# A change to a kernel

A Trainium2 kernel in raw Bass. Each change is traced through the code before it is run; then its result is given, and at the end why.

## The inputs

From the reference program:

~~~python
D_MODEL = 1024
BATCH = 1
SEQ = 256
DEPTH = 2
N_EVEN = (DEPTH + 1) // 2
N_ODD = DEPTH // 2
EPS = 1e-6
ATTN_WIDTH = D_MODEL // 2
CONV_WIDTH = D_MODEL // 2
DA_HEADS = 4
DA_HEAD_DIM = ATTN_WIDTH // (2 * DA_HEADS)
DA_V_DIM = 2 * DA_HEAD_DIM
Q_BLOCK = 128
CONV_KERNEL = 31
CONV_GROUPS = 8
AB_IN_WIDTH = 3 * ATTN_WIDTH + 2 * CONV_WIDTH
HGRN_HEADS = 8
HGRN_KDIM = D_MODEL // HGRN_HEADS
HGRN_VDIM = D_MODEL // HGRN_HEADS
HGRN_CHUNK = 32
HGRN_IN_WIDTH = 4 * D_MODEL
FFN_DENSE = 2816
N_EXPERTS = 8
TOP_K = 2
FFN_EXPERT = 3584
kernel_name = 'hybrid_diffattn_conformer_hgrn2_moe'
_drawn_inputs = setup_inputs
def setup_inputs(seed: int = 0) -> dict:
    key = jax.random.key(seed)
    ks = jax.random.split(key, 22)
    def normal(k, shape, scale):
        return jax.random.normal(k, shape, jnp.float32) * scale
    def gain(k, shape):
        return 1.0 + normal(k, shape, 0.02)
    return {
        'x': normal(ks[0], (BATCH, SEQ, D_MODEL), 1.0),
        'mix_norm': gain(ks[1], (DEPTH, D_MODEL)),
        'ffn_norm': gain(ks[2], (DEPTH, D_MODEL)),
        'ab_w_in': normal(ks[3], (N_EVEN, D_MODEL, AB_IN_WIDTH), D_MODEL ** -0.5),
        'ab_w_out': normal(ks[4], (N_EVEN, ATTN_WIDTH + CONV_WIDTH, D_MODEL), (ATTN_WIDTH + CONV_WIDTH) ** -0.5),
        'da_q_gain': gain(ks[5], (N_EVEN, DA_HEAD_DIM)),
        'da_k_gain': gain(ks[6], (N_EVEN, DA_HEAD_DIM)),
        'da_lambda': normal(ks[7], (N_EVEN, 4, DA_HEAD_DIM), 0.1),
        'da_subln': gain(ks[8], (N_EVEN, DA_V_DIM)),
        'conv_dw': normal(ks[9], (N_EVEN, CONV_KERNEL, CONV_WIDTH), CONV_KERNEL ** -0.5),
        'conv_dw_bias': normal(ks[10], (N_EVEN, CONV_WIDTH), 0.01),
        'conv_gn_gain': gain(ks[11], (N_EVEN, CONV_WIDTH)),
        'conv_gn_bias': normal(ks[12], (N_EVEN, CONV_WIDTH), 0.01),
        'hgrn_w_in': normal(ks[13], (N_ODD, D_MODEL, HGRN_IN_WIDTH), D_MODEL ** -0.5),
        'hgrn_lb_logits': normal(ks[14], (N_ODD, HGRN_HEADS * HGRN_KDIM), 0.5),
        'hgrn_norm': gain(ks[15], (N_ODD, D_MODEL)),
        'hgrn_w_out': normal(ks[16], (N_ODD, D_MODEL, D_MODEL), D_MODEL ** -0.5),
        'ffn_w_in': normal(ks[17], (N_EVEN, D_MODEL, 2 * FFN_DENSE), D_MODEL ** -0.5),
        'ffn_w_out': normal(ks[18], (N_EVEN, FFN_DENSE, D_MODEL), FFN_DENSE ** -0.5),
        'moe_router': normal(ks[19], (N_ODD, D_MODEL, N_EXPERTS), D_MODEL ** -0.5),
        'moe_w_in': normal(ks[20], (N_ODD, N_EXPERTS, D_MODEL, 2 * FFN_EXPERT), D_MODEL ** -0.5),
        'moe_w_out': normal(ks[21], (N_ODD, N_EXPERTS, FFN_EXPERT, D_MODEL), FFN_EXPERT ** -0.5),
    }
def setup_inputs(seed=0):
    import zlib
    import numpy as np
    out = dict(_drawn_inputs(seed))
    spreads = {}
    factors = {'da_k_gain': 9.224,
     'conv_dw_bias': 3.763,
     'conv_gn_gain': 13.393,
     'conv_gn_bias': 26.574,
     'hgrn_norm': 28.762,
     'da_subln': 6.353,
     'ffn_norm': 6.685}
    for name, (base, spread) in spreads.items():
        noise = np.random.default_rng([zlib.crc32(name.encode()), seed]).standard_normal(out[name].shape)
        drawn = base * np.exp(spread * noise) if base else spread * noise
        out[name] = __import__('jax').numpy.asarray(drawn.astype(out[name].dtype))
    for name, factor in factors.items():
        out[name] = (out[name] * factor).astype(out[name].dtype)
    return out
~~~

## The kernel

This version passes the check below. Parts that the changes do not touch are left out, as marked.

~~~python
import math
from contextlib import ExitStack
import concourse.bass as bass
from concourse import mybir
ALU = mybir.AluOpType
ACT = mybir.ActivationFunctionType
AX = mybir.AxisListType
F32 = mybir.dt.float32
F32R = mybir.dt.float32r
BF16 = mybir.dt.bfloat16
I8 = mybir.dt.int8
I32 = mybir.dt.int32
P = 128
T = 256
TT = T // P
D = 1024
KC = D // P
UC = 256
UNIT = KC * UC
OC = UNIT // D
R = 6
S = 3
POOL_FROM, POOL_TO = 3, 13
EPS = 1e-6
HEADS = 4
HD = 64
TAPS = 31
PE_TAPS = 6
# ... lines 29 to 34 left out
U_AB_OUT, N_OUT = 10, 4
U_FFN = 14
FFN_STEPS = 11
U_HG_IN, N_HG_IN = U_FFN + 3 * FFN_STEPS, 16
U_HG_OUT = U_HG_IN + N_HG_IN
U_MOE = U_HG_OUT + N_OUT
# ... lines 41 to 43 left out
HG_ORDER = [1024 + 256 * i for i in range(4)] + [256 * i for i in range(4)] \
    + [3072 + 256 * i for i in range(3)] + [2048 + 256 * i for i in range(4)] + [3072 + 256 * 3]
C_MIX, C_FFN, C_HN, C_LB, C_DWB, C_GG, C_GB, C_SUB, C_QG, C_KG = 0, 16, 32, 40, 48, 52, 56, 60, 61, 62
N_PAR = 63
# ... lines 48 to 53 stand in the diff
        def sb(name, shape, dt=F32):
            return ctx.enter_context(nc.sbuf_tensor(name, shape, dt))
        def sem(name):
            return ctx.enter_context(nc.semaphore(name))
        bank = ctx.enter_context(nc.psum_tensor("bank", [P, 8, 512], F32))
        raw = sb("raw", [P, R, UNIT])
        w_h = sb("w_h", [P, S, UNIT], F32R)
        w_l = sb("w_l", [P, S, UNIT], F32R)
        x = sb("x", [P, TT, D])
        xn = sb("xn", [P, TT, D])
        h_h = sb("h_h", [P, KC, T], F32R)
        h_l = sb("h_l", [P, KC, T], F32R)
        ident = sb("ident", [P, P])
        ones = sb("ones", [P, P])
        mean_all = sb("mean_all", [P, P])
        mean_64 = sb("mean_64", [P, P])
        before = sb("before", [P, P])
        slot_no = sb("slot_no", [P, 2, P])
        expert_no = sb("expert_no", [P, NE])
# ... lines 73 to 79 stand in the diff
        flag = sb("flag", [P, 1], I32)
        warm = sb("warm", [P, 16])
        ident_h = sb("ident_h", [P, P], BF16)
        span = sb("span", [P, 5, 2, P], F32R)
        lmask = sb("lmask", [P, 7, P], I8)
        def phase(items):
            made = []
            with ExitStack() as inner:
                for n, shape, dt in items:
                    made.append(inner.enter_context(nc.sbuf_tensor(n, shape, dt)))
            return made
        (par_rows, dw_rows, lam_rows, lam_prod, lam, ident_b, mask_b, conv_in, conv_y, sig, q_raw, sq, rs, q_t, k_t, v_n,
         p_0, p_1, w_t, smx, nmx, ssum, rsum) = phase([
            ("par_rows", [P, P], F32), ("dw_rows", [P, P], F32), ("lam_rows", [P, 4, HD], F32), ("lam_prod", [P, 2, HD], F32),
            ("lam", [P, 8], F32), ("ident_b", [P, P], BF16), ("mask_b", [P, P], BF16),
            ("conv_in", [P, 4, TAPS - 1 + T], F32), ("conv_y", [P, 4, T], F32),
            ("sig", [P, 512], F32), ("q_raw", [P, 4, 512], F32), ("sq", [P, 2, 512], F32), ("rs", [P, 2, 512], F32),
            ("q_t", [P, HEADS, T], F32), ("k_t", [P, HEADS, T], F32), ("v_n", [P, TT, 512], F32),
            ("p_0", [P, 2, HEADS, P], F32), ("p_1", [P, 2, HEADS, T], F32), ("w_t", [P, HEADS, 384], F32),
# ... lines 99 to 102 left out
        key_t, qry_t, val_n, lf_h, lf_l, att, dq, dk, decay, lb = phase([
            ("key_t", [P, HH, T], F32), ("qry_t", [P, HH, T], F32), ("val_n", [P, TT, D], F32),
            ("lf_h", [P, TT, D], F32R), ("lf_l", [P, TT, D], F32R), ("att", [P, HH, 3, P], F32),
            ("dq", [P, 2, 512], F32), ("dk", [P, 2, 512], F32), ("decay", [P, 2, 512], F32), ("lb", [P, 5, HH], F32)])
        (gain_row, x_g, x_b, logit_t, logit, pick, rank, comb, sel, scat, hs_h, hs_l, m_silu, m_act, ma_h, ma_l,
         y_h, y_l) = phase([
            ("gain_row", [P, D], F32), ("x_g", [P, TT, D], F32), ("x_b", [P, 3, TT, D], BF16), ("logit_t", [NE, T], F32),
# ... lines 110 to 112 left out
            ("sel", [P, 2, P], BF16), ("scat", [P, T], F32R),
            ("hs_h", [P, KC, P], F32R), ("hs_l", [P, KC, P], F32R), ("m_silu", [P, UC], F32), ("m_act", [P, UC], F32),
            ("ma_h", [P, 2, UC], F32R), ("ma_l", [P, 2, UC], F32R), ("y_h", [P, D], F32R), ("y_l", [P, D], F32R)])
        diag = w_t[:].rearrange("p h (a t) -> p (h a) t", t=P)
        gate_t = xn[:].rearrange("p a (b t) -> p (a b) t", t=T)
# ... lines 118 to 124 left out
        w_in = [sem(f"w_in{i}") for i in range(R)]
        w_high, w_used = sem("w_high"), sem("w_used")
        w_low, w_low_pool = sem("w_low"), sem("w_low_pool")
        x_in, par_in, lam_in, rout_in, gain_in = sem("x_in"), sem("par_in"), sem("lam_in"), sem("rout_in"), sem("gain_in")
# ... lines 129 to 135 stand in the diff
        qk_raw, qk_sq, qk_ms, qk_ln, qk_rs, q_n, v_cp = (sem(k) for k in "qk_raw qk_sq qk_ms qk_ln qk_rs q_n v_cp".split())
        s_sc, s_mx, s_nm, s_ex, s_rc, s_p0, s_w = (sem(k) for k in "s_sc s_mx s_nm s_ex s_rc s_p0 s_w".split())
        a_t, a_wt, a_o, a_sq, a_ms, a_ln, a_rs, a_of, a_h, a_l = (sem(f"a_{k}") for k in "t wt o sq ms ln rs of h l".split())
        g_m, g_c, g_sq, g_v, g_ln, g_rs, g_n, g_s, g_h, g_l = (sem(f"g_{k}") for k in "m c sq v ln rs n s h l".split())
        f_silu, f_mul, f_high, f_low = (sem(f"f_{k}") for k in "silu mul high low".split())
        hg_ev, hg_d, hg_ln, hg_t, hg_h, hg_l, hg_gg, hg_z = (sem(f"hg_{k}") for k in "ev d ln t h l gg z".split())
        hd, hd_cp, sp_d, sp_e, sp_m, sp_k, sp_s, sp_c0, sp_c1 = (sem(k) for k in "hd hd_cp sp_d sp_e sp_m sp_k sp_s sp_c0 sp_c1".split())
        o_o, o_sq, o_ms, o_ln, o_rs, o_n, o_g, o_h, o_l = (sem(f"o_{k}") for k in "o sq ms ln rs n g h l".split())
        r_high, r_low, r_lt, r_lc, r_lg, r_d, r_e, r_rank, r_flag = (sem(f"r_{k}") for k in "high low lt lc lg d e rank flag".split())
        x_gain, x_part = sem("x_gain"), sem("x_part")
        m_sel, m_gat, m_pt, m_scat, m_hh, m_hl = (sem(f"m_{k}") for k in "sel gat pt scat hh hl".split())
        m_si, m_mul, m_t, m_ah, m_al, m_yh, m_yl, m_sc, m_add = (sem(f"m_{k}") for k in "si mul t ah al yh yl sc add".split())
        stored = sem("stored")
        n_const = {}
        def in_cols(w):
            return w.rearrange("(c p) f -> p c f", p=P)
        def out_rows(w):
            return w.rearrange("(s c p) d -> s p c d", p=P, c=OC)
# ... lines 154 to 181 left out
        def split_high(act, u0, rounds=0):
            act.wait_ge(w_in[u0 % R], 16 * (u0 // R + 1) + 16 * rounds)
            if u0 >= S:
                act.wait_ge(w_used, u0 - S + 1 + R * rounds)
            act.activation(w_h[:, u0 % S, :], raw[:, u0 % R, :], ACT.Copy).then_inc(w_high, 1)
        def split_low(eng, u0, rounds=0):
            eng.wait_ge(w_high, u0 + 1 + R * rounds)
            eng.tensor_tensor(w_l[:, u0 % S, :], raw[:, u0 % R, :], w_h[:, u0 % S, :],
                              ALU.subtract).then_inc(w_low_pool if POOL_FROM <= u0 < POOL_TO else w_low, 1)
# ... lines 191 to 196 left out
        def _(pool):
            made = [0]
            def step(ins):
                made[0] += 1
                ins.then_inc(const, 1)
                pool.wait_ge(const, made[0])
            def select(view, pattern, base, cm, op=ALU.is_ge, fill=0.0):
                step(pool.affine_select(out=view, in_=view, compare_op=op, fill=fill, base=base, pattern=pattern,
# ... lines 205 to 210 stand in the diff
            with nc.allow_non_contiguous_dma(reason="small parameters, loaded once"):
                param_rows(pool, par_in_pool, (A["conv_dw_bias"], C_DWB), (A["conv_gn_gain"], C_GG), (A["conv_gn_bias"], C_GB))
                pool.dma_start(lam_rows[:], A["da_lambda"].rearrange("o a b -> o (a b)").to_broadcast([P, 4 * HD])).then_inc(lam_in, 16)
# ... lines 214 to 236 left out
            for u in range(POOL_FROM, POOL_TO):
                if u == POOL_TO - 1:
                    pool.wait_ge(par_cp, 2)
                    for c in range(2):
                        for k in range(PE_TAPS):
                            col = (TAPS - PE_TAPS + k) * 4 + 2 + c
                            pool.tensor_scalar(diag[:, c * PE_TAPS + k, :], ident[:], dw[:, col:col + 1], None, ALU.mult).then_inc(c_diag, 1)
# ... lines 244 to 261 left out
            def gate_gain(heads):
                for h in heads:
                    pool.tensor_scalar(gate_t[:, h, :], gate_t[:, h, :], par[:, C_HN + h:C_HN + h + 1], None,
                                       ALU.mult).then_inc(hg_gg, 1)
# ... lines 266 to 269 left out
            for g in range(GROUPS):
# ... lines 271 to 275 left out
                for li in range(2):
                    if 2 * p + li < 7:
                        h = LEVELS[2 * p + li]
                        ins = pool.tensor_tensor(half_of(level_of(dk, g, li), h, 0), half_of(k, h, 0),
                                                 half_of(level_of(decay, g, li), h, 0), ALU.mult)
                    elif tt == 0:
                        ins = pool.tensor_tensor(level_of(dk, g, li), k, level_of(decay, g, li), ALU.mult)
                ins.then_inc(sp_k, 1)
            pool.wait_ge(hg_ev, 20)
            gate_gain((HH - 2, HH - 1))
            pool.wait_ge(o_ms, 4)
# ... lines 287 to 293 stand in the diff
                    pool.wait_ge(x_part, 2 * part + tt + 1)
                    dst = x_g[:, tt, :] if part == 0 else x_b[:, 2, tt, :]
                    pool.tensor_tensor(dst, x_g[:, tt, :], x_b[:, part, tt, :], ALU.subtract).then_inc(x_gain, 1)
        @block.sync
        def _(sp):
            for tt in range(TT):
                sp.dma_start(x[:, tt, :], A["x"][0, tt * P:(tt + 1) * P, :]).then_inc(x_in, 16)
            sp.wait_ge(const, n_const["rows"])
            with nc.allow_non_contiguous_dma(reason="small parameters, loaded once"):
                sp.dma_start(dw_rows[0:TAPS * 4, :], A["conv_dw"].rearrange("o k (c p) -> (o k c) p", p=P)).then_inc(par_in, 16)
                param_rows(sp, par_in, (A["ffn_norm"], C_FFN), (A["hgrn_norm"], C_HN), (A["hgrn_lb_logits"], C_LB))
            for i in range(N_AB_IN):
                load(sp, U_AB_IN + i, as_in, ab_in[:, :, AB_ORDER[i]:AB_ORDER[i] + UC])
            for i in range(N_OUT):
                load(sp, U_AB_OUT + i, as_out, ab_out[i])
# ... lines 309 to 345 left out
            def moe_round(r):
                u = U_MOE + r * NE * MOE_UNITS
# ... lines 348 to 350 left out
            moe_a(U_MOE, 0, 0, 0)
            moe_b(U_MOE + 1, 0, 0, 0)
            moe_a(U_MOE + 2, 0, 1, 0)
# ... lines 354 to 359 left out
                sp.wait_ge(m_add, over * (4 * (NE + 1)) + (4 * NE + 3 + 2 * tt))
                sp.dma_start(out[0, tt * P:(tt + 1) * P, :], x[:, tt, :]).then_inc(stored, 16)
            sp.wait_ge(stored, 16 * TT)
# ... lines 363 to 372 stand in the diff
                    b = j if n == 3 else 4 + j
                    for c in range(2):
# ... lines 375 to 390 stand in the diff
            dve.wait_ge(par_t, 2)
            dve.tensor_copy(dw[:], bank[:, 1, 0:P]).then_inc(par_cp, 1)
            dve.wait_ge(par_cp, 2)
            dve.tensor_scalar(par[:, C_SUB:C_SUB + 1], par[:, C_SUB:C_SUB + 1], 1.0 - LAM_INIT, None, ALU.mult).then_inc(sub_g, 1)
            norm_low(0, C_MIX)
            split_low(dve, 1)
            split_low(dve, 2)
            dve.wait_ge(lam_in, 16)
            for i in range(2):
                dve.tensor_tensor(lam_prod[:, i, :], lam_rows[:, 2 * i, :], lam_rows[:, 2 * i + 1, :], ALU.mult).then_inc(lam_d, 1)
            dve.wait_ge(lam_d, 2)
            dve.tensor_reduce(lam[:, 0:2], lam_prod[:], AX.X, ALU.add).then_inc(lam_d, 1)
            def conv_value(i):
                dve.wait_ge(c_s, i + 1)
                dve.tensor_tensor(conv_in[:, 2 * i:2 * i + 2, TAPS - 1:], bank[:, 0, :].rearrange("p (a t) -> p a t", a=2),
                                  sig[:].rearrange("p (a t) -> p a t", a=2), ALU.mult).then_inc(c_g, 1)
            def conv_taps(i, first, end):
                if first == 0:
                    dve.wait_ge(c_g, i + 1)
                    for c in (2 * i, 2 * i + 1):
                        dve.tensor_scalar(conv_y[:, c, :], conv_in[:, c, 0:T], dw[:, c:c + 1], par[:, C_DWB + c:C_DWB + c + 1],
                                          ALU.mult, ALU.add).then_inc(c_y, 1)
                    first = 1
                with dve.Fori(first, end) as k:
                    for c in (0, 1):
                        ch = 2 * i + c
                        dve.wait_ge(c_y, k * 2 + (2 * TAPS * i + c - 1))
                        dve.scalar_tensor_tensor(out=conv_y[:, ch, :], in0=conv_in[:, ch, bass.ds(k, T)],
                                                 scalar=dw[:, bass.ds(k * 4 + ch, 1)], in1=conv_y[:, ch, :],
                                                 op0=ALU.mult, op1=ALU.add).then_inc(c_y, 1)
            def qk_norm(i):
                dst, col = (q_t, C_QG) if i < 2 else (k_t, C_KG)
                dve.wait_ge(qk_rs, i + 1)
                dve.scalar_tensor_tensor(out=dst[:, 2 * (i % 2):2 * (i % 2) + 2, :],
                                         in0=q_raw[:, i, :].rearrange("p (a t) -> p a t", a=2), scalar=par[:, col:col + 1],
                                         in1=rs[:, i % 2, :].rearrange("p (a t) -> p a t", a=2),
                                         op0=ALU.mult, op1=ALU.mult).then_inc(q_n, 1)
            dve.wait_ge(const, n_const["early"])
# ... lines 429 to 441 left out
            dve.tensor_scalar(lam[:, 5:6], lam[:, 4:5], -LAM_INIT, None, ALU.add).then_inc(lam_d, 1)
            def row_max(b):
# ... lines 444 to 448 left out
                dve.tensor_scalar(nmx[:, idx:idx + n], smx[:, idx:idx + n], -HD ** -0.5, None, ALU.mult).then_inc(s_nm, 1)
            def weights(qt, pr):
# ... lines 451 to 454 left out
                dve.tensor_scalar(rsum[:, 8 * qt + 4:8 * qt + 8], rsum[:, 8 * qt + 4:8 * qt + 8], lam[:, 5:6], None, ALU.mult).then_inc(s_rc, 1)
                dve.wait_ge(s_rc, 2 * qt + 2)
                for h in range(HEADS):
                    dve.wait_ge(s_p0, 4 * qt + h + 1)
                    dve.scalar_tensor_tensor(out=pr[:, 0, h, :], in0=pr[:, 1, h, :], scalar=rsum[:, 8 * qt + 4 + h:8 * qt + 5 + h],
                                             in1=pr[:, 0, h, :], op0=ALU.mult, op1=ALU.add).then_inc(s_w, 1)
# ... lines 461 to 473 left out
            dve.tensor_tensor(conv_y[:, 2:4, :], bank[:, 0, :].rearrange("p (a t) -> p a t", a=2), conv_y[:, 2:4, :],
                              ALU.add).then_inc(c_sum, 1)
# ... lines 476 to 478 left out
            for b in range(2):
                dve.wait_ge(a_rs, b + 1)
                dve.scalar_tensor_tensor(out=q_raw[:, b, :], in0=bank[:, 6 + b, :], scalar=par[:, C_SUB:C_SUB + 1], in1=rs[:, b, :],
                                         op0=ALU.mult, op1=ALU.mult).then_inc(a_of, 1)
# ... lines 483 to 490 left out
            for b in range(2):
                dve.wait_ge(g_rs, b + 1)
                v = conv_y[:, 2 * b:2 * b + 2, :]
                dve.tensor_tensor(v, v, rs[:, b, :].rearrange("p (a t) -> p a t", a=2), ALU.mult).then_inc(g_n, 1)
            for b in range(2):
                dve.wait_ge(g_h, b + 1)
                dve.tensor_tensor(h_l[:, 4 + 2 * b:6 + 2 * b, :], conv_y[:, 2 * b:2 * b + 2, :], h_h[:, 4 + 2 * b:6 + 2 * b, :],
# ... lines 498 to 509 stand in the diff
                if s0:
                    dve.wait_ge(f_low, j2 + s0)
                dve.tensor_tensor(act_f[:], silu_g[:], bank[:, 2 + par_s, :], ALU.mult).then_inc(f_mul, 1)
            def ffn_low(s0, j2, par_s):
                dve.wait_ge(f_high, j2 + (s0 + 1))
                dve.tensor_tensor(act_l[:, par_s, :], act_f[:], act_h[:, par_s, :], ALU.subtract).then_inc(f_low, 1)
            def ffn_step(s0, j, par_s, last=False):
# ... lines 517 to 524 stand in the diff
            with dve.Fori(0, 4) as j:
# ... lines 526 to 535 stand in the diff
            dve.wait_ge(lb_d, 3)
            dve.tensor_tensor(lb[:, 3, :], lb[:, 1, :], lb[:, 2, :], ALU.mult).then_inc(lb_d, 1)
            dve.wait_ge(lb_d, 4)
            dve.tensor_tensor(lb[:, 0, :], lb[:, 3, :], lb[:, 3, :], ALU.subtract).then_inc(lb_d, 1)
            dve.wait_ge(lb_d, 5)
            dve.tensor_scalar(lb[:, 4, :], lb[:, 0, :], -1.0, 1.0, ALU.mult, ALU.add).then_inc(lb_d, 1)
# ... lines 542 to 544 left out
            for i in range(N_HG_IN - 1):
                if i < 4:
                    dve.wait_ge(hg_ev, 2 * i + 2)
                    for h in (2 * i, 2 * i + 1):
                        dve.tensor_scalar(log_f[:, h, :], log_f[:, h, :], lb[:, 4, h:h + 1], lb[:, 0, h:h + 1],
                                          ALU.mult, ALU.add).then_inc(hg_z, 1)
                        dve.tensor_scalar(key_t[:, h, :], key_t[:, h, :], lb[:, 4, h:h + 1], None, ALU.mult).then_inc(hg_d, 1)
                    dve.wait_ge(hg_z, 2 * i + 4)
                    dve.tensor_scalar(log_f[:, 2 * i:2 * i + 2, :], log_f[:, 2 * i:2 * i + 2, :], 1.2e-38, None, ALU.max).then_inc(hg_d, 1)
                split_low(dve, U_HG_IN + i + 3)
                if i == 13:
                    for q in range(4):
                        tt, hq = q // 2, q % 2
                        dve.wait_ge(hg_h, q + 1)
                        v = slice(hq * 512, (hq + 1) * 512)
                        dve.tensor_tensor(lf_l[:, tt, v], bank[:, 2 + q, :], lf_h[:, tt, v], ALU.subtract).then_inc(hg_l, 1)
            for q in range(4):
                tt, hq = q // 2, q % 2
                dve.wait_ge(hd, q + 1)
                dve.tensor_tensor(att[:, 4 * hq:4 * hq + 4, 2 * tt, :], bank[:, 2 + q, :].rearrange("p (h t) -> p h t", h=4),
                                  ident[:].unsqueeze(1).to_broadcast([P, 4, P]), ALU.mult).then_inc(hd_cp, 1)
# ... lines 566 to 596 left out
            dve.wait_ge(const, n_const["all"])
# ... lines 598 to 611 left out
            for j in range(4):
                dve.wait_ge(o_rs, j + 1)
                dve.tensor_tensor(o_nrm(j), bank[:, O_BANK[j], :], o_inv(j), ALU.mult).then_inc(o_n, 1)
                if j >= 1:
                    hg_low(j - 1)
                if j == 3:
                    split_low(dve, U_HG_OUT + 2)
                    dve.wait_ge(hg_gg, HH)
                dve.wait_ge(o_n, j + 1)
# ... lines 621 to 632 stand in the diff
                ins.then_inc(r_d, 1)
                dve.wait_ge(r_d, done[0])
            def wide(v):
                return v.unsqueeze(2).to_broadcast([P, TT, NE])
            ordr = expert_no[:].unsqueeze(1).to_broadcast([P, TT, NE])
            dve.wait_ge(r_lt, 1)
            dve.tensor_copy(logit_t[:], bank[0:NE, 4, 0:T]).then_inc(r_lc, 1)
            dve.wait_ge(r_lg, 1)
            step(dve.tensor_copy(logit[:, 0, :, :], bank[:, 5, 0:TT * NE].rearrange("p (a e) -> p a e", a=TT)))
            for k in range(2):
# ... lines 643 to 645 left out
                step(dve.tensor_tensor(logit[:, 2, :, :], logit[:, 1, :, :], ordr, ALU.mult))
                step(dve.tensor_reduce(pick[:, 2 + k, :], logit[:, 2, :, :], AX.X, ALU.max))
                step(dve.tensor_tensor(sl, ordr, wide(pick[:, 2 + k, :]), ALU.is_equal))
                if k == 0:
                    step(dve.scalar_tensor_tensor(out=logit[:, 3, :, :], in0=sl, scalar=-3.0e38, in1=src, op0=ALU.mult, op1=ALU.add))
            step(dve.tensor_tensor(pick[:, 4, :], pick[:, 1, :], pick[:, 0, :], ALU.subtract))
            n_const["exp"] = done[0]
            step(dve.tensor_tensor(logit[:, 6, :, :], logit[:, 4, :, :], logit[:, 5, :, :], ALU.add))
            n_const["sel"] = done[0]
            dve.wait_ge(r_e, 1)
            step(dve.tensor_scalar(pick[:, 6, :], pick[:, 5, :], 1.0, None, ALU.add))
# ... lines 657 to 672 left out
            def residual_part(e, tt, n):
                for half in range(2):
                    dve.wait_ge(m_sc, n * 4 + (2 * tt + half + 1))
                    v = x[:, tt, half * 512:(half + 1) * 512]
                    dve.scalar_tensor_tensor(out=v, in0=bank[:, 5 + half, :], scalar=comb[:, bass.ds(e + tt * (NE + 1), 1)], in1=v,
                                             op0=ALU.mult, op1=ALU.add).then_inc(m_add, 1)
# ... lines 679 to 683 left out
            def moe_mul(g, b):
                dve.wait_ge(m_si, g + 1)
                dve.tensor_tensor(m_act[:], m_silu[:], bank[:, b, UC:2 * UC], ALU.mult).then_inc(m_mul, 1)
# ... lines 687 to 697 left out
            def moe_round(r):
# ... lines 699 to 712 left out
                with dve.Fori(0, NE) as e:
# ... lines 714 to 732 left out
                    split_low(dve, u + 42, q)
                    split_low(dve, u + 43, q)
# ... lines 735 to 738 left out
                    split_low(dve, u + 44, q)
# ... lines 740 to 746 left out
        def _(act):
            act.wait_ge(const, n_const["rows"])
            with nc.allow_non_contiguous_dma(reason="small parameters, loaded once"):
                param_rows(act, par_in, (A["mix_norm"], C_MIX), (A["da_subln"], C_SUB))
                for c in (0, 1):
                    act.dma_start(par_rows[C_QG:C_QG + 1, c * HD:(c + 1) * HD], A["da_q_gain"]).then_inc(par_in, 16)
                    act.dma_start(par_rows[C_KG:C_KG + 1, c * HD:(c + 1) * HD], A["da_k_gain"]).then_inc(par_in, 16)
            tables = [0]
# ... lines 755 to 774 stand in the diff
                for j in range(4):
                    act.wait_ge(n_t, 4 * n + j + 1)
                    b = j if n == 3 else 4 + j
                    for c in range(2):
                        act.activation(h_h[:, 2 * j + c, :], bank[:, b, c * T:(c + 1) * T], ACT.Copy,
                                       scale=par[:, col + 2 * j + c:col + 2 * j + c + 1]).then_inc(n_high, 1)
            def inv_rms(n, count, src, dst, ready, ln, rs_sem, before=None):
                for i in range(n, n + count):
                    act.wait_ge(ready, i + 1)
                    if before is not None and before(i):
                        act.wait_ge(*before(i))
                    act.activation(dst(i), src(i), ACT.Ln, bias=eps[:]).then_inc(ln, 1)
                for i in range(n, n + count):
# ... lines 788 to 796 stand in the diff
                inv_rms(i, 2, lambda i: bank[:, 6 + i % 2, :], lambda i: rs[:, i % 2, :], qk_ms, qk_ln, qk_rs,
                        lambda i: (q_n, i - 1) if i >= 2 else None)
            def values(u):
                act.activation(v_n[:, :, (u - 8) * UC:(u - 7) * UC], bank[:, u % 2, :].rearrange("p (a f) -> p a f", a=TT),
                               ACT.Copy).then_inc(v_cp, 1)
            for u in range(N_AB_IN - 1):
                act.wait_ge(w_used, u + 1)
                if u in (1, 3):
                    if u == 3:
                        act.wait_ge(c_g, 1)
                    act.activation(sig[:], bank[:, 1, :], ACT.Sigmoid).then_inc(c_s, 1)
                if 4 <= u < 8:
# ... lines 809 to 812 left out
                    act.activation(sq[:, i % 2, :], bank[:, u % 2, :], ACT.Square).then_inc(qk_sq, 1)
# ... lines 814 to 819 left out
            act.activation(lam[:, 2:4], lam[:, 0:2], ACT.Exp).then_inc(lam_e, 1)
            def numerators(b):
                act.wait_ge(s_nm, b + 1)
                n = 4 if b < 2 else 2
                for g in range(n):
# ... lines 825 to 828 left out
                    act.activation(dst, bank[:, 2 + b, g * w:(g + 1) * w], ACT.Exp, scale=HD ** -0.5,
                                   bias=nmx[:, idx:idx + 1], accum_out=ssum[:, idx:idx + 1]).then_inc(s_ex, 1)
            def scaled(qt, pr):
                act.wait_ge(s_rc, 2 * qt + 1)
                for h in range(HEADS):
                    act.activation(pr[:, 0, h, :], pr[:, 0, h, :], ACT.Copy,
                                   scale=rsum[:, 8 * qt + h:8 * qt + h + 1]).then_inc(s_p0, 1)
# ... lines 836 to 841 left out
            act.wait_ge(w_used, N_AB_IN)
# ... lines 843 to 849 left out
            for b in range(2):
                act.wait_ge(a_o, b + 1)
                act.activation(sq[:, b, :], bank[:, 6 + b, :], ACT.Square).then_inc(a_sq, 1)
            inv_rms(0, 2, lambda b: bank[:, b, :], lambda b: rs[:, b, :], a_ms, a_ln, a_rs, lambda b: (q_n, 4))
# ... lines 854 to 856 left out
            table(ACT.Ln)
            for b in range(2):
                act.wait_ge(g_c, b + 1)
                act.wait_ge(a_ms, b + 1)
                act.activation(sq[:, b, :].rearrange("p (a t) -> p a t", a=2), conv_y[:, 2 * b:2 * b + 2, :], ACT.Square).then_inc(g_sq, 1)
            inv_rms(0, 2, lambda b: bank[:, 2 + b, :], lambda b: rs[:, b, :], g_v, g_ln, g_rs, lambda b: (a_of, b + 1))
            table(ACT.Silu)
            for b in range(2):
                act.wait_ge(g_n, b + 1)
                for c in (2 * b, 2 * b + 1):
                    act.activation(conv_y[:, c, :], conv_y[:, c, :], ACT.Silu, scale=par[:, C_GG + c:C_GG + c + 1],
                                   bias=par[:, C_GB + c:C_GB + c + 1]).then_inc(g_s, 1)
                act.wait_ge(g_s, 2 * b + 2)
                act.activation(h_h[:, 4 + 2 * b:6 + 2 * b, :], conv_y[:, 2 * b:2 * b + 2, :], ACT.Copy).then_inc(g_h, 1)
            act.wait_ge(rout_in, 16)
            act.activation(router_h[:], router[:], ACT.Copy).then_inc(r_high, 1)
# ... lines 873 to 881 stand in the diff
                    act.wait_ge(f_mul, s0 + j2)
                act.activation(silu_g[:], bank[:, s_par, :], ACT.Silu).then_inc(f_silu, 1)
            def ffn_high(s0, j2, s_par):
                act.wait_ge(f_mul, s0 + j2 + 1)
                if s0 >= 2:
                    act.wait_ge(w_used, U_FFN + 3 * s0 - 1 + (j2 * 3))
# ... lines 888 to 904 left out
                    split_high(act, U_FFN + 11 + 3 * k, j)
            ffn_gate(10, 0, 0, U_FFN + 30)
            split_high(act, U_FFN + 33)
# ... lines 908 to 916 stand in the diff
                act.wait_ge(w_used, U_HG_IN + i + 1)
                src = bank[:, (U_HG_IN + i) % 2, :].rearrange("p (a t) -> p a t", a=2)
                c = 2 * (i % 4)
                if i < 4:
                    act.activation(log_f[:, c:c + 2, :], src, ACT.Sigmoid).then_inc(hg_ev, 1)
                    act.activation(key_t[:, c:c + 2, :], src, ACT.Sigmoid, scale=-1.0).then_inc(hg_ev, 1)
                elif i < 8:
                    act.activation(qry_t[:, c:c + 2, :], src, ACT.Silu).then_inc(hg_ev, 1)
                elif i < 11:
                    if i == 8:
                        act.wait_ge(n_t, 12)
# ... lines 928 to 930 left out
                split_high(act, U_HG_IN + i + 3)
                if i == 11:
                    for q in range(4):
                        act.wait_ge(hg_d, 3 * 4)
                        act.activation(log_f[:, 2 * q:2 * q + 2, :], log_f[:, 2 * q:2 * q + 2, :], ACT.Ln).then_inc(hg_ln, 1)
# ... lines 936 to 940 left out
            for g in range(GROUPS):
# ... lines 942 to 945 left out
                act.activation(decay[:, g % 2, :], bank[:, (0, 1, 6)[g % 3], :], ACT.Exp).then_inc(sp_e, 1)
            table(ACT.Ln)
            for j in range(4):
                act.wait_ge(o_o, j + 1)
                act.activation(o_sqs(j), bank[:, O_BANK[j], :], ACT.Square).then_inc(o_sq, 1)
            inv_rms(0, 4, lambda j: bank[:, 2 + j, :], o_inv, o_ms, o_ln, o_rs)
            table(ACT.Silu)
            act.wait_ge(w_used, U_HG_OUT)
            for j in range(4):
                if j == 3:
                    act.activation(gate_t[:, HH - 2:HH, :], bank[:, 2, :].rearrange("p (a t) -> p a t", a=2), ACT.Silu).then_inc(hg_ev, 1)
                    split_high(act, U_HG_OUT + 2)
                act.wait_ge(o_g, j + 1)
                act.activation(h_h[:, 2 * j:2 * j + 2, :], o_nrm(j).rearrange("p (a t) -> p a t", a=2), ACT.Copy).then_inc(o_h, 1)
# ... lines 960 to 967 stand in the diff
                    act.activation(x_b[:, part, tt, :], x_g[:, tt, :], ACT.Copy).then_inc(x_part, 1)
            act.wait_ge(r_d, n_const["exp"])
            act.activation(pick[:, 5, :], pick[:, 4, :], ACT.Exp).then_inc(r_e, 1)
# ... lines 971 to 974 left out
            def moe_gate(g, first, b_par, b_used):
                act.wait_ge(w_used, b_used)
                if not first:
# ... lines 978 to 988 left out
            def moe_round(r):
                u = U_MOE + r * NE * MOE_UNITS
# ... lines 991 to 994 left out
                with act.Fori(0, NE) as e:
# ... lines 996 to 998 left out
                    act.wait_ge(w_used, e * MOE_UNITS + (u + 2))
# ... lines 1000 to 1008 left out
                    act.activation(scat[:], bank[:, 7, 0:T], ACT.Copy).then_inc(m_scat, 1)
# ... lines 1010 to 1016 left out
                    act.wait_ge(w_used, e * MOE_UNITS + (u + 42))
# ... lines 1018 to 1026 left out
        def _(pe):
            def three(o, a_high, a_low, b_high, b_low, start, stop):
                pe.matmul(o, a_high, b_high, start=start, stop=False, skip_group_check=True)
                pe.matmul(o, a_high, b_low, start=False, stop=False, skip_group_check=True)
                return pe.matmul(o, a_low, b_high, start=False, stop=stop, skip_group_check=True)
            def keep_warm(n, b):
                for _ in range(n):
                    pe.matmul(bank[:, b, :].rearrange("p (a t) -> p a t", a=4), ident_h[:],
                              ident_h[:].unsqueeze(1).to_broadcast([P, 4, P]), start=True, stop=True)
            def unit_to_features(u0, b, rounds=0, norm=None):
                wait_split(pe, u0, rounds)
                wh, wl = as_in(w_h, u0 % S), as_in(w_l, u0 % S)
                for mch in range(2):
                    f = slice(mch * P, (mch + 1) * P)
                    for c in range(KC):
                        if norm is not None and mch == 0:
                            pe.wait_ge(n_low, KC * norm + c + 1)
                        last = three(bank[:, b, mch * T:(mch + 1) * T], wh[:, c, f], wl[:, c, f], h_h[:, c, :], h_l[:, c, :],
                                     c == 0, c == KC - 1)
                last.then_inc(w_used, 1)
            def unit_to_tokens(u0, b, midway=None):
                wait_split(pe, u0)
                wh, wl = as_in(w_h, u0 % S), as_in(w_l, u0 % S)
                for tt in range(TT):
                    if tt == 1 and midway is not None:
                        midway()
                    t = slice(tt * P, (tt + 1) * P)
                    for c in range(KC):
                        last = three(bank[:, b, tt * UC:(tt + 1) * UC], h_h[:, c, t], h_l[:, c, t], wh[:, c, :], wl[:, c, :],
                                     c == 0, c == KC - 1)
                last.then_inc(w_used, 1)
# ... lines 1058 to 1084 stand in the diff
            pe.wait_ge(par_in_pool, 16 * 3)
            pe.transpose(bank[:, 0, 0:P], par_rows[:], ident[:]).then_inc(par_t, 1)
            pe.transpose(bank[:, 1, 0:P], dw_rows[:], ident[:]).then_inc(par_t, 1)
            pe.wait_ge(par_cp, 2)
            free = {2: (c_g, 1), 3: (c_s, 1), 4: (c_g, 2), 5: (c_s, 2), 6: (qk_sq, 1), 7: (qk_sq, 2), 8: (qk_sq, 3), 9: (qk_sq, 4)}
            def qk_mean(i):
# ... lines 1091 to 1093 left out
                pe.matmul(bank[:, 6 + i % 2, :], mean_64[:], sq[:, i % 2, :], start=True, stop=True).then_inc(qk_ms, 1)
# ... lines 1095 to 1103 left out
            keep_warm(20, 1)
# ... lines 1105 to 1122 left out
            for c in range(2):
                for k in range(PE_TAPS):
                    first = TAPS - PE_TAPS + k
# ... lines 1126 to 1128 left out
            for h in range(HEADS):
# ... lines 1130 to 1132 left out
                pe.transpose(bank[:, 2 + h, 2 * P:3 * P], p_1[:, 0, h, P:2 * P], ident[:]).then_inc(a_t, 1)
# ... lines 1134 to 1149 left out
            for b in range(2):
                pe.wait_ge(a_sq, b + 1)
                pe.matmul(bank[:, b, :], mean_all[:], sq[:, b, :], start=True, stop=True).then_inc(a_ms, 1)
# ... lines 1153 to 1155 left out
            def variances():
                for b in range(2):
                    pe.wait_ge(g_sq, b + 1)
                    pe.matmul(bank[:, 2 + b, :], mean_64[:], sq[:, b, :], start=True, stop=True).then_inc(g_v, 1)
# ... lines 1160 to 1164 left out
            def ffn_out_unit(s0, j, b, first, last_unit, u0=None):
                pe.wait_ge(f_low, j * 2 + (s0 + 1))
                unit_out(U_FFN + 3 * s0 + 4 if u0 is None else u0, lambda c, tt: act_h[:, b, c * T + tt * P:c * T + (tt + 1) * P],
                         lambda c, tt: act_l[:, b, c * T + tt * P:c * T + (tt + 1) * P], first, last_unit, j)
            def ffn_body(s0, j, b):
                nb = 1 - b
                if s0:
                    pe.wait_ge(f_silu, j * 2 + s0)
                unit_to_features(U_FFN + 3 * s0 + 2, nb, j)
                if s0:
                    pe.wait_ge(f_mul, j * 2 + s0)
# ... lines 1176 to 1253 left out
            pe.wait_ge(const, n_const["all"])
# ... lines 1255 to 1277 left out
            for c in range(KC):
                pe.wait_ge(n_low, KC * 3 + c + 1)
# ... lines 1280 to 1287 left out
            pe.wait_ge(r_d, n_const["sel"])
            s0, s1 = logit[:, 6, 0, :], logit[:, 6, 1, :]
# ... lines 1290 to 1320 left out
            def moe_in(u0, b, half, rounds):
                wait_split(pe, u0, rounds)
                wh, wl = as_in(w_h, u0 % S), as_in(w_l, u0 % S)
# ... lines 1324 to 1326 left out
                last.then_inc(w_used, 1)
# ... lines 1328 to 1332 left out
            def moe_out(u0, g, b, first, last_unit, rounds, turn=None):
                pe.wait_ge(m_al, g + 1)
                wait_split(pe, u0, rounds)
                wh, wl = as_out(w_h, u0 % S), as_out(w_l, u0 % S)
# ... lines 1337 to 1344 left out
                last.then_inc(w_used, 1)
# ... lines 1346 to 1400 left out
~~~

## The check

Each version is built for the chip and then run in the instruction-level simulator with its race detector on. The run must end, and the outputs must be finite and agree with the reference within bounds. A version can fail by a data race, a semaphore race, a deadlock, NaN or inf, wrong values, a read of memory that it has not written, or a refusal by the build. The simulator fills memory that was never written with NaN and refuses most reads of bytes that still belong to an earlier tile.

## Change 1, to the kernel above

~~~diff
--- before.py
+++ after.py
@@ -48,6 +48,7 @@
 LEVELS = [1, 2, 4, 8, 16, 32, 64]
 PAIRS = 4
 O_BANK = (7, 6, 0, 1)
+WARM = (0, 4, 4, 4)
 GROUPS = PAIRS * (HH // 2) * TT
 def build(nc, A, out):
     with ExitStack() as ctx:
@@ -73,7 +74,8 @@
         par = sb("par", [P, P])
         dw = sb("dw", [P, P])
         eps = sb("eps", [P, 1])
-        n_stat = sb("n_stat", [P, 4, 3, TT])
+        n_stat = sb("n_stat", [P, 4, 5, TT])
+        rs_diag = sb("rs_diag", [P, TT, P])
         router = sb("router", [P, KC, NE])
         router_h = sb("router_h", [P, KC, NE], F32R)
         router_l = sb("router_l", [P, KC, NE], F32R)
@@ -129,7 +131,8 @@
         par_in_pool = sem("par_in_pool")
         par_t, par_cp = sem("par_t"), sem("par_cp")
         const, dve_const = sem("const"), sem("dve_const")
-        n_sq, n_ln, n_rs, n_xn, n_t, n_high, n_low = (sem(f"n_{k}") for k in "sq ln rs xn t high low".split())
+        n_sq, n_eps, n_ln, n_rs, n_diag, n_xn, n_t, n_high, n_low = (
+            sem(f"n_{k}") for k in "sq eps ln rs diag xn t high low".split())
         o_part, x_add = sem("o_part"), sem("x_add")
         lam_d, lam_e, sub_g, lb_d = sem("lam_d"), sem("lam_e"), sem("sub_g"), sem("lb_d")
         c_s, c_g, c_y, c_diag, c_pe, c_sum = (sem(k) for k in "c_s c_g c_y c_diag c_pe c_sum".split())
@@ -205,6 +208,7 @@
                                         channel_multiplier=cm))
             step(pool.memset(ident[:], 0.0))
             select(ident[:], [[-1, P]], 0, 1, ALU.not_equal, 1.0)
+            n_const["ident"] = made[0]
             step(pool.memset(par_rows[:], 0.0))
             step(pool.memset(dw_rows[:], 0.0))
             n_const["rows"] = made[0]
@@ -287,7 +291,7 @@
             pool.dma_start(gain_row[:], A["ffn_norm"][1:2, :].to_broadcast([P, D])).then_inc(gain_in, 16)
             pool.wait_ge(gain_in, 16)
             for tt in range(TT):
-                pool.wait_ge(n_xn, 2 * 3 + tt + 1)
+                pool.wait_ge(n_xn, tt + 1)
                 pool.tensor_tensor(x_g[:, tt, :], xn[:, tt, :], gain_row[:], ALU.mult).then_inc(x_gain, 1)
             for part in range(2):
                 for tt in range(TT):
@@ -363,10 +367,28 @@
         @block.vector
         def _(dve):
             dve.memset(eps[:], EPS).then_inc(dve_const, 1)
-            def norm_scale(n):
-                dve.wait_ge(n_rs, n + 1)
-                for tt in range(TT):
-                    dve.tensor_scalar(xn[:, tt, :], x[:, tt, :], n_stat[:, n, 2, tt:tt + 1], None, ALU.mult).then_inc(n_xn, 1)
+            def add_part(n, tt, half):
+                if tt + half < 2:
+                    dve.wait_ge(o_part, 3 * (n - 1) + 2 * tt + half + 1)
+                else:
+                    dve.wait_ge(w_used, (U_FFN, U_HG_IN, U_MOE)[n - 1])
+                v = x[:, tt, half * 512:(half + 1) * 512]
+                dve.tensor_tensor(v, bank[:, 4 + 2 * tt + half, :], v, ALU.add).then_inc(x_add, 1)
+            def norm_eps(n, tt):
+                dve.wait_ge(n_sq, 4 * n + 2 * tt + 1)
+                dve.tensor_scalar(n_stat[:, n, 2, tt:tt + 1], n_stat[:, n, 0, tt:tt + 1], 1.0 / D, EPS, ALU.mult, ALU.add).then_inc(n_eps, 1)
+            def norm_diag(n, tt):
+                dve.wait_ge(n_rs, TT * n + tt + 1)
+                dve.tensor_scalar(rs_diag[:, tt, :], ident[:], n_stat[:, n, 4, tt:tt + 1], None, ALU.mult).then_inc(n_diag, 1)
+            def residual_norm(n):
+                add_part(n, 0, 0)
+                add_part(n, 0, 1)
+                norm_eps(n, 0)
+                add_part(n, 1, 0)
+                norm_diag(n, 0)
+                add_part(n, 1, 1)
+                norm_eps(n, 1)
+                norm_diag(n, 1)
             def norm_low(n, col):
                 for j in range(4):
                     dve.wait_ge(n_high, 8 * n + 2 * j + 2)
@@ -375,16 +397,11 @@
                         dve.scalar_tensor_tensor(out=h_l[:, 2 * j + c, :], in0=bank[:, b, c * T:(c + 1) * T],
                                                  scalar=par[:, col + 2 * j + c:col + 2 * j + c + 1], in1=h_h[:, 2 * j + c, :],
                                                  op0=ALU.mult, op1=ALU.subtract).then_inc(n_low, 1)
-            def residual(units):
-                for tt in range(TT):
-                    if tt == 0:
-                        dve.wait_ge(o_part, {U_FFN: 1, U_HG_IN: 2, U_MOE: 3}[units])
-                    else:
-                        dve.wait_ge(w_used, units)
-                    for half in range(2):
-                        v = x[:, tt, half * 512:(half + 1) * 512]
-                        dve.tensor_tensor(v, bank[:, 4 + 2 * tt + half, :], v, ALU.add).then_inc(x_add, 1)
-            norm_scale(0)
+            dve.wait_ge(const, n_const["ident"])
+            for tt in range(TT):
+                norm_eps(0, tt)
+            for tt in range(TT):
+                norm_diag(0, tt)
             split_low(dve, 0)
             dve.wait_ge(par_t, 1)
             dve.tensor_copy(par[:], bank[:, 0, 0:P]).then_inc(par_cp, 1)
@@ -498,12 +515,12 @@
                                   ALU.subtract).then_inc(g_l, 1)
             dve.wait_ge(r_high, 1)
             dve.tensor_tensor(router_l[:], router[:], router_h[:], ALU.subtract).then_inc(r_low, 1)
-            for u in range(U_AB_OUT, U_FFN - 1):
+            for u in range(U_AB_OUT, U_FFN - 2):
                 split_low(dve, u + 3)
-            residual(U_FFN)
-            norm_scale(1)
+            residual_norm(1)
+            norm_low(1, C_FFN)
+            split_low(dve, U_FFN + 1)
             split_low(dve, U_FFN + 2)
-            norm_low(1, C_FFN)
             def ffn_mul(s0, j2, par_s, used):
                 dve.wait_ge(w_used, used)
                 dve.wait_ge(f_silu, j2 + (s0 + 1))
@@ -517,8 +534,8 @@
                 ffn_mul(s0, j * 2, par_s, j * 6 + (U_FFN + (3 * s0 + 1 if s0 else 2)))
                 split_low(dve, U_FFN + 3 * s0 + 3, j)
                 ffn_low(s0, j * 2, par_s)
-                split_low(dve, U_FFN + 3 * s0 + 4, j)
                 if not last:
+                    split_low(dve, U_FFN + 3 * s0 + 4, j)
                     split_low(dve, U_FFN + 3 * s0 + 5, j)
             ffn_step(0, 0, 0)
             ffn_step(1, 0, 1)
@@ -526,10 +543,10 @@
                 ffn_step(2, j, 0)
                 ffn_step(3, j, 1)
             ffn_step(10, 0, 0, True)
-            residual(U_HG_IN)
-            norm_scale(2)
+            residual_norm(2)
+            norm_low(2, C_MIX + 8)
+            split_low(dve, U_HG_IN + 1)
             split_low(dve, U_HG_IN + 2)
-            norm_low(2, C_MIX + 8)
             dve.tensor_tensor(lb[:, 0, :], par[:, C_LB:C_LB + HH], par[:, C_LB:C_LB + HH], ALU.subtract).then_inc(lb_d, 1)
             dve.wait_ge(lb_d, 2)
             dve.reciprocal(lb[:, 2, :], lb[:, 1, :]).then_inc(lb_d, 1)
@@ -621,12 +638,14 @@
                 v = o_nrm(j).rearrange("p (a t) -> p a t", a=2)
                 dve.tensor_tensor(v, v, gate_t[:, 2 * j:2 * j + 2, :], ALU.mult).then_inc(o_g, 1)
             hg_low(3)
-            for u in range(U_HG_OUT, U_MOE - 1):
+            for u in range(U_HG_OUT, U_MOE - 2):
                 split_low(dve, u + 3)
-            residual(U_MOE)
-            norm_scale(3)
+            residual_norm(3)
+            norm_low(3, C_FFN + 8)
+            for tt in range(TT):
+                dve.tensor_scalar(xn[:, tt, :], x[:, tt, :], n_stat[:, 3, 4, tt:tt + 1], None, ALU.mult).then_inc(n_xn, 1)
+            split_low(dve, U_MOE + 1)
             split_low(dve, U_MOE + 2)
-            norm_low(3, C_FFN + 8)
             done = [0]
             def step(ins):
                 done[0] += 1
@@ -755,20 +774,27 @@
             def table(func):
                 act.activation(warm[:, tables[0]:tables[0] + 1], eps[:], func)
                 tables[0] += 1
+            def log_exp_table():
+                act.preload_act_table_set("natural_log_exp_and_others")
             def norm_sums(n):
                 act.wait_ge(dve_const, 1)
-                table(ACT.Ln)
+                log_exp_table()
+                def rsqrt(tt):
+                    act.wait_ge(n_sq, 4 * n + 2 * tt + 2)
+                    act.wait_ge(n_eps, TT * n + tt + 1)
+                    act.activation(n_stat[:, n, 3, tt:tt + 1], n_stat[:, n, 1, tt:tt + 1], ACT.Ln, scale=1.0 / D,
+                                   bias=n_stat[:, n, 2, tt:tt + 1]).then_inc(n_ln, 1)
+                    act.wait_ge(n_ln, TT * n + tt + 1)
+                    act.activation(n_stat[:, n, 4, tt:tt + 1], n_stat[:, n, 3, tt:tt + 1], ACT.Exp, scale=-0.5).then_inc(n_rs, 1)
                 for tt in range(TT):
-                    if n == 0:
-                        act.wait_ge(x_in, 16 * TT)
-                    else:
-                        act.wait_ge(x_add, 4 * (n - 1) + 2 * (tt + 1))
-                        act.wait_ge(n_t, 4 * n)
-                    act.activation(xn[:, tt, :], x[:, tt, :], ACT.Square, accum_out=n_stat[:, n, 0, tt:tt + 1]).then_inc(n_sq, 1)
-                act.wait_ge(n_sq, TT * (n + 1))
-                act.activation(n_stat[:, n, 1, :], n_stat[:, n, 0, :], ACT.Ln, scale=1.0 / D, bias=eps[:]).then_inc(n_ln, 1)
-                act.wait_ge(n_ln, n + 1)
-                act.activation(n_stat[:, n, 2, :], n_stat[:, n, 1, :], ACT.Exp, scale=-0.5).then_inc(n_rs, 1)
+                    for half in range(2):
+                        if n == 0:
+                            act.wait_ge(x_in, 16 * TT)
+                        else:
+                            act.wait_ge(x_add, 4 * (n - 1) + 2 * tt + half + 1)
+                        v = slice(half * 512, (half + 1) * 512)
+                        act.activation(xn[:, tt, v], x[:, tt, v], ACT.Square, accum_out=n_stat[:, n, half, tt:tt + 1]).then_inc(n_sq, 1)
+                    rsqrt(tt)
             def norm_high(n, col):
                 if n == 0:
                     act.wait_ge(par_cp, 1)
@@ -788,9 +814,9 @@
                     act.wait_ge(ln, i + 1)
                     act.activation(dst(i), dst(i), ACT.Exp, scale=-0.5).then_inc(rs_sem, 1)
             norm_sums(0)
-            table(ACT.Sigmoid)
             split_high(act, 0)
             norm_high(0, C_MIX)
+            table(ACT.Sigmoid)
             split_high(act, 1)
             split_high(act, 2)
             def qk_inv(i):
@@ -873,9 +899,9 @@
             for u in range(U_AB_OUT, U_FFN - 1):
                 split_high(act, u + 3)
             norm_sums(1)
+            norm_high(1, C_FFN)
             table(ACT.Silu)
             split_high(act, U_FFN + 2)
-            norm_high(1, C_FFN)
             def ffn_gate(s0, j2, s_par, a_used):
                 act.wait_ge(w_used, a_used)
                 if not (isinstance(j2, int) and s0 + j2 == 0):
@@ -908,9 +934,9 @@
             ffn_high(10, 0, 0)
             split_high(act, U_FFN + 34)
             norm_sums(2)
+            norm_high(2, C_MIX + 8)
             table(ACT.Sigmoid)
             split_high(act, U_HG_IN + 2)
-            norm_high(2, C_MIX + 8)
             act.wait_ge(lb_d, 1)
             act.activation(lb[:, 1, :], lb[:, 0, :], ACT.Exp).then_inc(lb_d, 1)
             for i in range(N_HG_IN - 1):
@@ -960,8 +986,8 @@
             for u in range(U_HG_OUT, U_MOE - 1):
                 split_high(act, u + 3)
             norm_sums(3)
+            norm_high(3, C_FFN + 8)
             split_high(act, U_MOE + 2)
-            norm_high(3, C_FFN + 8)
             for part in range(2):
                 for tt in range(TT):
                     act.wait_ge(x_gain, 2 * part + tt + 1)
@@ -1058,27 +1084,40 @@
             def unit_out(u0, ah, al, first, last_unit, rounds=0, midway=None):
                 wait_split(pe, u0, rounds)
                 wh, wl = as_out(w_h, u0 % S), as_out(w_l, u0 % S)
-                for c in range(OC):
-                    if c == 1 and midway is not None:
-                        midway()
+                def part(c, tt, half):
+                    v = slice(half * 512, (half + 1) * 512)
+                    return three(bank[:, 4 + 2 * tt + half, :], ah(c, tt), al(c, tt), wh[:, c, v], wl[:, c, v],
+                                 first and c == 0, last_unit and c == OC - 1)
+                if last_unit:
                     for tt in range(TT):
                         for half in range(2):
-                            v = slice(half * 512, (half + 1) * 512)
-                            last = three(bank[:, 4 + 2 * tt + half, :], ah(c, tt), al(c, tt), wh[:, c, v], wl[:, c, v],
-                                         first and c == 0, last_unit and c == OC - 1)
-                        if last_unit and c == OC - 1 and tt == 0:
-                            last.then_inc(o_part, 1)
+                            for c in range(OC):
+                                last = part(c, tt, half)
+                            if tt + half < 2:
+                                last.then_inc(o_part, 1)
+                else:
+                    for c in range(OC):
+                        if c == 1 and midway is not None:
+                            midway()
+                        for tt in range(TT):
+                            for half in range(2):
+                                last = part(c, tt, half)
                 last.then_inc(w_used, 1)
             def norm_turn(n):
+                if n:
+                    keep_warm(3, 3)
+                    pe.wait_ge(x_add, 4 * n)
                 for tt in range(TT):
-                    pe.wait_ge(n_xn, TT * n + tt + 1)
+                    pe.wait_ge(n_diag, TT * n + tt + 1)
                     for j in range(4):
                         b = j if n == 3 else 4 + j
                         for c in range(2):
-                            last = pe.transpose(bank[:, b, c * T + tt * P:c * T + (tt + 1) * P],
-                                                xn[:, tt, (2 * j + c) * P:(2 * j + c + 1) * P], ident[:])
+                            last = pe.matmul(bank[:, b, c * T + tt * P:c * T + (tt + 1) * P],
+                                             x[:, tt, (2 * j + c) * P:(2 * j + c + 1) * P], rs_diag[:, tt, :], start=True, stop=True)
                         if tt == TT - 1:
                             last.then_inc(n_t, 1)
+                    if tt == 0:
+                        keep_warm(WARM[n], 4 if n == 3 else 3)
             pe.wait_ge(const, n_const["rows"])
             norm_turn(0)
             pe.wait_ge(par_in, 16 * 10)
~~~

### Trace

1. Hunks in order.
   - `WARM = (0, 4, 4, 4)`.
   - `n_stat` grows to five rows, and `rs_diag` [P, 2, 128] F32 is new.
   - Semaphores `n_eps` and `n_diag` are new.
   - `n_const["ident"]` is recorded in the pool block.
   - The pool waits `n_xn >= tt + 1`.
   - `norm_scale` and `residual` become `add_part`, `norm_eps`, `norm_diag` and `residual_norm`.
   - The start of DVE changes, and some `split_low` calls move behind `norm_low`. The last `ffn_step` loses one.
   - `xn` is scaled only for norm 3.
   - ACT `norm_sums` works on halves and preloads a table set. `norm_high` moves earlier.
   - `unit_out` takes bank-major order in the last unit, with three `o_part` increments.
   - `norm_turn` multiplies `x` by `rs_diag` and adds `keep_warm` calls on banks 3 and 4.

2. Arithmetic of the norm. ACT accumulates the squares of half 0 in row 0 and of half 1 in row 1. DVE writes row 2 = row0/D + EPS. ACT then takes Ln(row1/D + row2) into row 3 and Exp(-0.5·) into row 4. That is rsqrt(mean + eps). The matmul gives `x.T @ diag(row 4)`, so out[d, t] = x[t, d]·rs[t], which is the old transpose of scaled `xn`. Off-diagonal zeros multiply finite x. Both operands are F32 in SBUF and each output is 128 columns of one bank, so they are legal.

3. Semaphore counts of the norm. `n_sq` rises 4 per norm. `norm_eps(n, tt)` waits 4n+2tt+1, which is half 0 of tt. `rsqrt` waits 4n+2tt+2, which is both halves. At n=0, tt=1 these are 3 and 4; at n=3, tt=1 they are 15 and 16. `n_eps`, `n_ln`, `n_rs` and `n_diag` each rise 2 per norm, and their waits are 2n+tt+1. Each has one incrementing engine, so no foreign increment can satisfy them.

4. Can DVE and ACT wait on each other? At n=1 DVE does add(0,0), add(0,1), then waits n_sq 5. ACT needs x_add 1 for that, which is done. ACT's second half needs x_add 2, also done, and its `rsqrt(0)` needs n_eps 3, which DVE gives. DVE goes on to add(1,0), then waits n_rs 3. ACT supplies it without needing x_add 3. Then add(1,1), norm_eps(1,1) and norm_diag(1,1) follow the same way. At n=0 DVE issues both eps steps before both diag steps, and ACT needs only the eps steps. No cycle.

5. `o_part`. The last unit runs (tt, half) over both c, and increments for tt+half<2: banks 4, 5 and 6. DVE waits 3(n-1)+1, +2, +3. Bank 7 is covered by `w_used` 14, 47 and 67 for units 13, 46 and 66. Does DVE reading bank 4 collide with PE? PE has moved to banks 5 to 7, and each increment sits on the final matmul of its bank, so the PSUM rule of the Trainium skill (same bank and quadrant must be kept apart) holds. The start flag stays at c == 0 of a first unit. `midway` is ignored for a last unit. The calls that pass it are left out, but `variances` must run before the units over chunks 4 to 7 of h can be fed, so it belongs to an earlier unit than 13.

6. `keep_warm(3, 3)` stands before `pe.wait_ge(x_add, 4 * n)`. Does another engine still read bank 3?
   - n=1: the last printed reader is ACT's Ln on `bank[:, 2 + b, :]`, b=1. From it follow g_rs, g_n, g_s, g_h and g_l, and the last output units multiply those features. PE's waits on them are in left-out lines, but the passing code needs them for correct operands.
   - n=2: the reader is `ffn_mul` with par 1, step 9. `ffn_out_unit` waits f_low for step 9, then for step 10, before this point. Step 10 uses bank 2.
   - n=3: the reader is the Ln of o_ms for j=1. It leads to o_rs, o_n, o_g, o_h and the output units.
   All close through data that PE has consumed.

7. The warm between tt 0 and 1 uses bank 3 for n=1,2 while the outputs are banks 4 to 7. For n=3 it uses bank 4 while the outputs are 0 to 3. Bank 4 was read by `add_part(3,0,0)`, and `x_add >= 12` was already met by PE. Banks 4 to 7 for n=1,2 are likewise free after x_add 4 and 8. ACT reads the norm banks only after `n_t`, which fires at tt=1.

8. Start flags inside one bank: each norm matmul has start and stop set and is never accumulated onto. Per the Trainium skill `first_mm` clears bits and not data, so the tt=0 columns survive the tt=1 matmuls.

9. Overwrites of `x` and `rs_diag`. PE now reads `x` itself. At the next norm DVE adds into `x` only after norm_low, which followed n_high, which followed n_t, the last matmul of all j. The same chain protects `rs_diag`. In the MoE, `residual_part` waits `m_sc`, later work of PE. First read of `x` at n=0: PE waits n_diag, behind n_rs, behind ACT's x_in 32. `ident` for DVE: `n_const["ident"]` is 2, after memset and select, and the pool block is traced before the vector block.

10. `xn` and its alias `gate_t`. The removed `n_t` wait guarded PE reads of `xn`, which no longer exist. ACT's squares at n=3 overwrite `gate_t`. Pool finished its gain before hg_gg 8, and DVE's products precede o_g 4, which ACT waited on. ACT's gate write at i==8 waits n_t 12, behind n_rs and so behind the squares. The final DVE `xn` scale comes after n_rs 8, so after the squares. The pool waits n_xn 1 and 2, and only these two increments exist in the printed lines. The old count 7, 8 goes with the three removed scales.

11. Split order. Low splits at the first output: u=10,11 give 13 and 14, then norm_low, then 15 and 16. The FFN's last step gives 47, and then 48 and 49 follow norm 2. The HGRN output gives 66 and 67, then 68 and 69. No unit is missed or doubled, and the order rises, so `w_low` counts hold. The first unit after each norm (14, 47, 67) is ready before it. ACT has split 15, 48 and 68 high before `norm_sums`, which needs w_used 13, 46 and 66, all reached without the norm. The high splits of 16, 49 and 69 need w_used 14, 47 and 67, reached at the end of the output unit.

12. ACT tables. `log_exp_table` names `natural_log_exp_and_others`. The Trainium skill, in "ScalarE: Activation LUTs", lists that set as holding both exp and ln. Square and Copy are cheap functions of the kind that fill every set. `table(...)` is called fewer times, so `warm` still suffices. Whether the builder has `preload_act_table_set` is not shown. At n=3 no Silu warm is owed.

13. Space and semaphores. Growth is 1024 + 64 bytes per partition. The total cannot be formed because buffers are left out. The visible fixed part is near 139.5 KiB, and the largest visible phase, the HGRN one, is near 64 KiB. With the growth this is about 204.6 KiB under roughly 208. `log_f` and the FFN buffers are declared in left-out lines and may be views or members of a phase, so the fit stays a small risk. Two more semaphores on roughly 130 remain below the 256 on the core, of which some are reserved.

14. Weighing. No printed line gives a certain fault. The riskiest new access is the warm write to bank 3 before the x_add wait, closed by f_low at n=2 and by the g_l and o_l chains otherwise. The next is PE's direct read of `x`, closed by n_t, n_high and n_low. Remaining doubts are the unseen space and the preload call. The forecast is a pass.

Verdict before the run: it passes the check (chance of passing: 83 in 100).

### Result

The version passed the check.

## Why change 1 passed

A near version failed with a data race:

~~~text
PsumBankConflict: PSUM bank conflict (core 0): DVE READ(bank) and the earlier PE WRITE(bank) both use PSUM bank 4, partitions 0-31, and nothing orders them: the earlier instruction is PE instruction #3219 and engine DVE is only synchronized with PE instructions through #3200.
Prior Instruction I-6650 :  PE Matmult out=[dt.float32@bank_set+2048:[[4096, 128], [1, 512]]] in=[dt.bfloat16@ident_h_set:[[128, 128], [0, 4], [1, 128]], dt.bfloat16@ident_h_set:[[128, 128], [1, 128]]] start_tensor_calc=True stop_tensor_calc=True tile_size=(128, 128) tile_position=(0, 0) 
[cut]
~~~

From that version to this one:

~~~diff
--- before.py
+++ after.py
@@ -1106,5 +1106,5 @@
             def norm_turn(n):
                 if n:
-                    keep_warm(3, 4 if n == 3 else 3)
+                    keep_warm(3, 3)
                     pe.wait_ge(x_add, 4 * n)
                 for tt in range(TT):
~~~

The easiest place to break is `keep_warm(3, 3)`, issued before `pe.wait_ge(x_add, 4 * n)`, while DVE may still be adding banks 4 to 7 into `x`. In the near version norm 3 warmed bank 4 there. The message names a PE bf16 `ident_h` matmul writing `bank_set+2048`, which is element 4 × 512 and so bank 4. A DVE READ of that bank is synchronized only through PE #3200, while the write is #3219. The reader is likely `add_part(3, 0, 0)`: its `o_part` wait covers the output matmuls of bank 4, and nothing orders it against the later warm.

The fixed line writes bank 3, which no residual add reads. Its earlier readers are finished: at n=2 `ffn_mul` of step 9, through `f_low`; at n=3 the Ln of `bank[:, 2 + j, :]` with j=1, through `o_rs`, `o_n`, `o_g` and the output features; at n=1 likewise through the group-norm chain. The PE waits for n=1 and n=3 are in left-out lines.

The second warm, `keep_warm(WARM[n], 4 if n == 3 else 3)`, may use bank 4 at n=3 because `x_add` has reached 12 by then.

The deciding rule, that two engines on one bank and partition quadrant must be ordered, comes from the message and the Trainium skill's page "PSUM — Partial Sum Buffer". That the passing version is clean on a chip is not run.

The trace in hindsight. The forecast was right. Step 6 decided it: it asked which engine still reads bank 3 before the `x_add` wait and followed each norm's last reader. Step 7 closed the later warm on bank 4 through `x_add >= 12`. Step 6 for n=1 and n=3 rested on left-out PE waits, and for n=2 on left-out calls of `ffn_out_unit`. Step 5 inferred where `midway` is passed, step 10 took `HH` as 8 in `hg_gg 8`, and step 13 could not form the full space total. The pass settles that the build has `preload_act_table_set`, that the buffers fit, and that the checker finds these accesses ordered.

To carry over. When filler matmuls are placed ahead of a wait, check that the PSUM bank they overwrite has no reader which only that later wait would cover, and trace the bank's last reader to a semaphore PE has already met.
